# A change to a kernel

A Trainium2 kernel in Tile. Each change is traced through the code before it is run; then its result is given, and at the end why.

## The reference

~~~python
import math
import jax, jax.numpy as jnp
from jax import lax
import numpy as np
D_MODEL = 1024
BATCH = 1
SEQ = 1024
DEPTH = 1
CHUNK = 64
HEAD_DIM = 64
POOL_WINDOWS = (2, 4, 8, 16)
POOL_WIDTH = D_MODEL // 4
POOL_GROUP = POOL_WIDTH // len(POOL_WINDOWS)
DSA_WIDTH = 3 * D_MODEL // 8
DSA_HEADS = DSA_WIDTH // HEAD_DIM
FOX_WIDTH = 3 * D_MODEL // 8
FOX_HEADS = FOX_WIDTH // HEAD_DIM
MIX_WIDTH = POOL_WIDTH + DSA_WIDTH + FOX_WIDTH
IDX_HEADS = 8
IDX_DIM = 32
DSA_TOPK_MAX = 256
DSA_QBLOCK = 32
FOX_QBLOCK = 128
RMS_EPS = 1e-6
IN_SIZES = (
    POOL_WIDTH, POOL_WIDTH,
    DSA_WIDTH, DSA_WIDTH, DSA_WIDTH, DSA_WIDTH,
    IDX_HEADS * IDX_DIM, IDX_DIM, IDX_HEADS,
    FOX_WIDTH, FOX_WIDTH, FOX_WIDTH, FOX_WIDTH,
    FOX_HEADS,
)
IN_COLS = 2 * POOL_WIDTH + 4 * DSA_WIDTH + IDX_HEADS * IDX_DIM + IDX_DIM + IDX_HEADS + 4 * FOX_WIDTH + FOX_HEADS
kernel_name = 'hybrid_pool_dsa_fox_chunk_causal'
def rmsnorm(x, g):
    xf = x.astype(jnp.float32)
    y = xf * lax.rsqrt(jnp.mean(xf * xf, axis=-1, keepdims=True) + RMS_EPS)
    return (y * g.astype(jnp.float32)).astype(x.dtype)
def split_columns(z):
    parts = []
    off = 0
    for n in IN_SIZES:
        parts.append(z[..., off:off + n])
        off += n
    return parts
def pool_mixer(v, w_grp, scale):
    B, L, _ = v.shape
    vf = v.astype(jnp.float32)
    cs = jnp.pad(jnp.cumsum(vf, axis=1), ((0, 0), (1, 0), (0, 0)))
    t = jnp.arange(L)
    outs = []
    for gi, w in enumerate(POOL_WINDOWS):
        sl = slice(gi * POOL_GROUP, (gi + 1) * POOL_GROUP)
        c = cs[:, :, sl]
        lo = jnp.maximum(t + 1 - w, 0)
        win_sum = c[:, t + 1] - c[:, lo]
        cnt = (t + 1 - lo).astype(jnp.float32)[None, :, None]
        outs.append(win_sum / cnt - vf[:, :, sl])
    p = jnp.stack(outs, axis=2).astype(v.dtype)
    y = jnp.einsum('blgc,gcd->blgd', p, w_grp).reshape(B, L, POOL_WIDTH)
    return y * scale
def dsa_mixer(q, k, v, iq, ik, iw, topk):
    B, L, H, dh = q.shape
    n_blocks = L // DSA_QBLOCK
    key_pos = jnp.arange(L)
    sm_scale = 1.0 / math.sqrt(dh)
    gather = jax.vmap(lambda arr, idx: arr[idx])
    def block(bi):
        start = bi * DSA_QBLOCK
        qb = lax.dynamic_slice_in_dim(q, start, DSA_QBLOCK, axis=1)
        iqb = lax.dynamic_slice_in_dim(iq, start, DSA_QBLOCK, axis=1)
        iwb = lax.dynamic_slice_in_dim(iw, start, DSA_QBLOCK, axis=1)
        qpos = start + jnp.arange(DSA_QBLOCK)
        limit = (qpos // CHUNK + 1) * CHUNK
        dots = jnp.einsum('bqhd,bsd->bqhs', iqb, ik).astype(jnp.float32)
        score = jnp.einsum('bqh,bqhs->bqs', iwb.astype(jnp.float32), jax.nn.relu(dots))
        admissible = key_pos[None, None, :] < limit[None, :, None]
        score = jnp.where(admissible, score, -jnp.inf)
        _, sel = lax.top_k(score, topk)
        valid = sel < limit[None, :, None]
        kg = gather(k, sel)
        vg = gather(v, sel)
        s = jnp.einsum('bqhd,bqkhd->bqhk', qb, kg).astype(jnp.float32) * sm_scale
        s = jnp.where(valid[:, :, None, :], s, -jnp.inf)
        p = jax.nn.softmax(s, axis=-1).astype(v.dtype)
        return jnp.einsum('bqhk,bqkhd->bqhd', p, vg)
    o = lax.map(block, jnp.arange(n_blocks))
    return jnp.transpose(o, (1, 0, 2, 3, 4)).reshape(B, L, H, dh)
def fox_mixer(q, k, v, log_f):
    B, L, H, dh = q.shape
    sm_scale = 1.0 / math.sqrt(dh)
    F = jnp.transpose(jnp.cumsum(log_f, axis=1), (0, 2, 1))
    outs = []
    for bi in range(L // FOX_QBLOCK):
        s0 = bi * FOX_QBLOCK
        e = s0 + FOX_QBLOCK
        s = jnp.einsum('bqhd,bkhd->bhqk', q[:, s0:e], k[:, :e]).astype(jnp.float32) * sm_scale
        s = s + F[:, :, s0:e, None] - F[:, :, None, :e]
        mask = jnp.arange(s0, e)[:, None] >= jnp.arange(e)[None, :]
        s = jnp.where(mask[None, None], s, -jnp.inf)
        p = jax.nn.softmax(s, axis=-1).astype(v.dtype)
        outs.append(jnp.einsum('bhqk,bkhd->bqhd', p, v[:, :e]))
    return jnp.concatenate(outs, axis=1)
def setup_inputs(seed: int = 0) -> dict:
    key = jax.random.key(seed)
    ks = jax.random.split(key, 9)
    x = jax.random.normal(ks[0], (BATCH, SEQ, D_MODEL), jnp.float32)
    w_in = jax.random.normal(ks[1], (DEPTH, D_MODEL, IN_COLS), jnp.float32) * D_MODEL ** -0.5
    norm_g = 1.0 + 0.02 * jax.random.normal(ks[2], (DEPTH, D_MODEL), jnp.float32)
    pool_w = jax.random.normal(ks[3], (DEPTH, len(POOL_WINDOWS), POOL_GROUP, POOL_GROUP), jnp.float32) * POOL_GROUP ** -0.5
    pool_scale = 1.0 + 0.1 * jax.random.normal(ks[4], (DEPTH, POOL_WIDTH), jnp.float32)
    fox_bf = 3.0 + 0.5 * jax.random.normal(ks[5], (DEPTH, FOX_HEADS), jnp.float32)
    w_out = jax.random.normal(ks[6], (DEPTH, MIX_WIDTH, D_MODEL), jnp.float32) * MIX_WIDTH ** -0.5
    final_g = 1.0 + 0.02 * jax.random.normal(ks[7], (D_MODEL,), jnp.float32)
    return {'x': x, 'w_in': w_in, 'norm_g': norm_g, 'pool_w': pool_w, 'pool_scale': pool_scale,
            'fox_bf': fox_bf, 'w_out': w_out, 'final_g': final_g}
def reference(x, w_in, norm_g, pool_w, pool_scale, fox_bf, w_out, final_g):
    B, L, _ = x.shape
    topk = min(DSA_TOPK_MAX, L // 4)
    idx_w_scale = IDX_HEADS ** -0.5
    for layer in range(DEPTH):
        h = rmsnorm(x, norm_g[layer])
        z = jnp.einsum('bld,dc->blc', h, w_in[layer])
        (pv, pg, dq, dk, dv, dg, iq, ik, iw, fq, fk, fv, fg, ff) = split_columns(z)
        a_out = pool_mixer(pv, pool_w[layer], pool_scale[layer]) * jax.nn.silu(pg)
        b_o = dsa_mixer(dq.reshape(B, L, DSA_HEADS, HEAD_DIM), dk.reshape(B, L, DSA_HEADS, HEAD_DIM),
                        dv.reshape(B, L, DSA_HEADS, HEAD_DIM), iq.reshape(B, L, IDX_HEADS, IDX_DIM),
                        ik, iw * idx_w_scale, topk)
        b_out = b_o.reshape(B, L, DSA_WIDTH) * jax.nn.silu(dg)
        log_f = jax.nn.log_sigmoid(ff.astype(jnp.float32) + fox_bf[layer].astype(jnp.float32))
        c_o = fox_mixer(fq.reshape(B, L, FOX_HEADS, HEAD_DIM), fk.reshape(B, L, FOX_HEADS, HEAD_DIM),
                        fv.reshape(B, L, FOX_HEADS, HEAD_DIM), log_f)
        c_out = c_o.reshape(B, L, FOX_WIDTH) * jax.nn.silu(fg)
        mixed = jnp.concatenate([a_out, b_out, c_out], axis=-1)
        x = x + jnp.einsum('blc,cd->bld', mixed, w_out[layer])
    return rmsnorm(x, final_g)
_drawn_inputs = setup_inputs
def setup_inputs(seed=0):
    import zlib
    import numpy as np
    out = dict(_drawn_inputs(seed))
    spreads = {}
    factors = {'norm_g': 5.933, 'fox_bf': 4.402, 'final_g': 2.861}
    for name, (base, spread) in spreads.items():
        noise = np.random.default_rng([zlib.crc32(name.encode()), seed]).standard_normal(out[name].shape)
        drawn = base * np.exp(spread * noise) if base else spread * noise
        out[name] = __import__('jax').numpy.asarray(drawn.astype(out[name].dtype))
    for name, factor in factors.items():
        out[name] = (out[name] * factor).astype(out[name].dtype)
    return out
~~~

## The kernel

This version passes the check below. Parts that the changes do not touch are left out, as marked.

~~~python
from contextlib import ExitStack
import concourse.bass as bass
import concourse.tile as tile
from concourse import mybir
from concourse._compat import with_exitstack
import concourse._compat as _compat
def _warn_once_fixed(msg, *args, **kwargs):
    kwargs.pop("level", None)
_compat.warn_once_per_call_stack = _warn_once_fixed
_compat.log.warn_once_per_call_stack = _warn_once_fixed
F32 = mybir.dt.float32
F32R = mybir.dt.float32r
BF = mybir.dt.bfloat16
I32 = mybir.dt.int32
AF = mybir.ActivationFunctionType
OP = mybir.AluOpType
AX = mybir.AxisListType
PSUM = bass.MemoryType.PSUM
DRAM = bass.MemoryType.DRAM
D = 1024
L = 1024
KT = 8
NT = 8
NH = 6
TOPK = 256
EPS = 1e-6
NEG = -1e30
LOW = -3.4028234663852886e38
(PV, PG, DQ, DK, DV, DG, IQ, IK, IW, FQ, FK, FV, FG, FF) = (
    0, 256, 512, 896, 1280, 1664, 2048, 2304, 2336, 2344, 2728, 3112, 3496, 3880)
PE, ACT, DVE, POOL, SP = "PE", "ACT", "DVE", "POOL", "SP"
def f32(ap):
    return ap.bitcast(F32)
class Buf:
    def __init__(self, tag, shape, dt, idx):
        self.tag, self.shape, self.dt, self.idx = tag, shape, dt, idx
        self.ap = None
        self.left = 0
        self.end = 0.0
        self.slot = None
    def __call__(self):
        return self.ap
class Slot:
    def __init__(self, space, off, size):
        self.space, self.off, self.size = space, off, size
        self.free = 0.0
        self.cur = None
        self.over = []
class Tag:
    def __init__(self, name, phase):
        self.name, self.phase = name, phase
        self.slots = []
        self.made = 0
        self.given = 0
        self.low = 0
        self.out = set()
class Op:
    __slots__ = ("eng", "fn", "dur", "pr", "seq", "deps", "bufs", "outs", "end", "left", "bytes", "lag", "tr", "lock")
class Plan:
    SLACK = 0.3
    LAT = {PE: 0.25, ACT: 0.2, DVE: 0.2, POOL: 0.2, SP: 0.1}
    def __init__(self):
        self.tags, self.ops, self.bufs = {}, [], []
        self.last_w, self.readers = {}, {}
        self.seq = 0
        self.spaces = {}
    def tag(self, name, space, size, offs, phase=0):
        t = self.tags.setdefault(name, Tag(name, phase))
        for o in offs:
            t.slots.append(Slot(space, o, size))
    def link(self):
        every = [(t, s) for t in self.tags.values() for s in t.slots]
        for t, s in every:
            s.over = [(t2, s2) for t2, s2 in every if s2 is not s and s2.space == s.space
                      and s2.off < s.off + s.size and s.off < s2.off + s2.size]
    def new(self, tag, shape, dt=F32):
        t = self.tags[tag]
        b = Buf(t, shape, dt, t.made)
        t.made += 1
        return b
    def op(self, eng, fn, dur, r=(), w=(), pr=0.0, nbytes=0, lag=0.0, tr=False, lock=False):
        o = Op()
        o.eng, o.fn, o.dur, o.pr, o.seq, o.bytes, o.lag = eng, fn, dur, pr, self.seq, nbytes, lag
# ... lines 84 to 117 left out
        best, at = None, 0.0
# ... lines 119 to 236 left out
    def emit(self, order):
        for o in order:
            for b in o.bufs:
                if b.ap is None:
                    self.place(b)
            o.fn()
def t_act(n, psum=False, acc=False):
    return (0.052 if psum else 0.094) + n / 1200.0 + (0.193 if acc else 0.0)
def t_dve(n, two=False, acc=False, fast=1):
    return (0.13 if two else 0.07) + n / 960.0 / fast + (0.065 if acc else 0.0) + 0.002
def t_pool(n):
    return 0.1 + n * 2.1 / 960.0
def t_mm(n):
    return 0.0675 if n < 0 else max(n * 0.41667e-3 + 0.0135, 0.107)
@with_exitstack
def tile_trunk(ctx: ExitStack, tc: tile.TileContext, x, w_in, norm_g, pool_w, pool_scale,
# ... lines 253 to 258 left out
    P = Plan()
    KB = 1024
    def lay(space, base, items, phase=0):
        for name, size, n in items:
            P.tag(name, space, size, [base + size * q for q in range(n)], phase)
            base += size * n
        return base
# ... lines 266 to 272 left out
    NC_ = 672
# ... lines 274 to 287 left out
    lay("F", f1 + 9 * KB + 4160, [("pq", 4160, 2), ("pw", KB, 1)], 1)
    lay("F", f1, [("mask", 9 * KB, 1)], 2)
    f3 = lay("F", f1 + 9 * KB, [("P", 2 * KB, 12), ("nf", 4 * KB, 2), ("ot", 2 * KB, 2), ("gt", 2 * KB, 2),
                                ("rx", 2 * KB, 2)], 2)
# ... lines 292 to 303 left out
    FSZ, RSZ = max(f2, f3) + 4160, r3
    P.tag("pv", "F", 4160, [FSZ - 4160, f1 + 9 * KB], 1)
    sb = ctx.enter_context(tc.tile_pool(name="sb", bufs=1))
    pp = ctx.enter_context(tc.tile_pool(name="pp", bufs=1, space=PSUM))
    scr = ctx.enter_context(tc.tile_pool(name="scr", bufs=1, space=DRAM))
    FA = sb.tile([128, FSZ // 4], F32, name="FA")
    RA = sb.tile([128, RSZ // 4], F32R, name="RA")
    P.spaces["F"], P.spaces["R"] = FA, RA
    P.spaces["PS"] = [pp.tile([128, 512], F32, name=f"bank{i}") for i in range(8)]
    def dram(name, shape, dt=F32):
        return scr.tile(shape, dt, name=name)
    def ld(dst, src, nbytes, r=(), w=(), pr=0.0):
        def fn():
            o, i = dst(), src()
            if o.dtype == F32R:
                o = f32(o)
            if i.dtype == F32R:
                i = f32(i)
            nc.sync.dma_start(o, i)
        P.op(SP, fn, 0.6, r, w, pr, nbytes)
    A = lambda fn, n, r, w, pr=0.0, psum=False, acc=False: P.op(ACT, fn, t_act(n, psum, acc), r, w, pr)
    V = lambda fn, n, r, w, pr=0.0, two=False, acc=False, fast=1, lock=None: P.op(
        DVE, fn, t_dve(n, two, acc, fast), r, w, pr, lock=(two or fast > 1) if lock is None else lock)
    G = lambda fn, n, r, w, pr=0.0: P.op(POOL, fn, t_pool(n), r, w, pr, lock=n > 4)
    M = lambda fn, n, r, w, pr=0.0: P.op(PE, fn, t_mm(n), r, w, pr, tr=n < 0)
    PR_NORM, PR_EV, PR_PJ = 0.0, -10.0, 10.0
    PR_DOT, PR_SEL, PR_W, PR_AT = 1.0, 5.0, 1.5, 2.0
    cc = P.new("c", [128, NC_])
    cpos = [0]
    def carve(n, dt=F32):
        w = n if dt != BF else n // 2
        o = cpos[0]
        cpos[0] += w
        assert cpos[0] <= NC_
        k = (cc, "c", o)
        def ap():
            a = cc()[:, o:o + w]
            return a if dt == F32 else a.bitcast(dt)
        return ap, k
    ident, k_ident = carve(128)
    iot, k_iot = carve(128)
    identb, k_identb = carve(128, BF)
    cmask, k_cmask = carve(128)
    half, k_half = carve(1)
    bfb, k_bfb = carve(NH)
    lom, k_lom = carve(1)
    for r, c in ((0, 0.0), (32, -1.0), (64, 0.0), (96, -1.0)):
        G(lambda r=r, c=c: nc.gpsimd.memset(lom()[r:r + 32], c), 1, [], [k_lom])
    xt0 = P.new("xt", [128, D])
    for u in range(2):
        ld(lambda u=u: xt0()[:, u * 512:u * 512 + 512], lambda u=u: x[0:128, u * 512:u * 512 + 512], 262144,
           w=[(xt0, u)], pr=-100)
    G(lambda: nc.gpsimd.iota(iot(), pattern=[[1, 128]], base=0, channel_multiplier=-1,
                             allow_small_or_imprecise_dtypes=True), 128, [], [k_iot])
    V(lambda: nc.vector.tensor_scalar(ident(), iot(), 0.0, None, op0=OP.is_equal), 128, [k_iot], [k_ident], -50)
# ... lines 359 to 365 left out
    ld(lambda: grow()[:, :D], lambda: norm_g[0:1, :], 4096, w=[(grow, 0)], pr=-101)
    G(lambda: nc.gpsimd.memset(grow()[:, D:], 1.0), 60, [], [(grow, 1)], -99)
    for u in range(2):
        P.op(PE, lambda u=u: nc.tensor.matmul(gb[u](), grow()[:, D:], grow()[:, u * 512:u * 512 + 512], start=True,
                                              stop=True), 1.7, [(grow, 0), (grow, 1)], [gb[u]], -99)
    ld(bfb, lambda: bass.AP(tensor=fox_bf.tensor, offset=fox_bf.offset, ap=[[0, 128], [1, NH]]), 3000, w=[k_bfb],
       pr=50)
    G(lambda: nc.gpsimd.memset(half(), -0.5), 1, [], [k_half])
    V(lambda: nc.vector.tensor_scalar(cmask(), iot(), 0.0, NEG, op0=OP.is_gt, op1=OP.mult), 128, [k_iot], [k_cmask],
      20)
    hT = [P.new("hT", [128, 2, KT, 512], F32R) for _ in range(2)]
    def hs(i):
        return hT[i // 4], slice(i % 4 * 128, i % 4 * 128 + 128)
    def split_w(Wh, Wl, src, c0, n, kw, kh, eng=POOL, pr=PR_W, rt="raw"):
        raw = P.new(rt, [128, 4, n])
        s = slice(4 * kh, 4 * kh + 4)
        kk = (kw, "w", kh, c0)
        ld(raw, lambda: src[kh * 512:kh * 512 + 512, c0:c0 + n].rearrange("(k p) c -> p k c", p=128), 512 * n * 4,
           w=[raw], pr=pr)
        A(lambda: nc.scalar.activation(Wh()[:, s, :], raw(), AF.Copy), 4 * n, [raw], [kk + ("h",)], pr)
        P.op(eng, lambda: (nc.gpsimd if eng == POOL else nc.vector).tensor_tensor(
            Wl()[:, s, :], raw(), f32(Wh()[:, s, :]), op=OP.subtract),
            t_pool(4 * n) if eng == POOL else t_dve(4 * n, True), [raw, kk + ("h",)], [kk + ("l",)], pr)
    def wkeys(kw, kh, cols):
        return [(kw, "w", kh, c, t) for c in cols for t in "hl"]
    def chunk(cols, pr=PR_W, engs=None, rts=None):
        W = P.new("Wt", [128, 2, KT, 384], F32R)
# ... lines 393 to 403 left out
    def mm3(p, n, a_h, a_l, b_h, b_l, keys, pr, first, last):
        def one(fa, fb, st, sp):
            M(lambda: nc.tensor.matmul(p()[:, :n], fa(), fb(), start=st, stop=sp), n, keys, [p], pr)
        one(a_h, b_h, first, False)
        one(a_h, b_l, False, False)
        one(a_l, b_h, False, last)
    def tokproj(i, W, pr):
        Wt, n, starts = W
        p = P.new("pj", [128, 512])
        H, t = hs(i)
        for k in range(KT):
            mm3(p, n, lambda k=k: H()[:, 0, k, t], lambda k=k: H()[:, 1, k, t],
                lambda k=k: Wt()[:, 0, k, :n], lambda k=k: Wt()[:, 1, k, :n],
                [(H, i, k // 4, "h"), (H, i, k // 4, "l")] + wkeys(Wt, k // 4, starts), pr, k == 0, k == KT - 1)
        return p
    def rstd(ss, k_ss, pr, more=0):
# ... lines 420 to 423 left out
        for e in range(1, more + 1):
            V(lambda e=e: nc.vector.scalar_tensor_tensor(v(), ss()[:, e:e + 1], 1.0 / D, v(), op0=OP.mult, op1=OP.add),
              1, [k_ss[e], (b, 0)], [(b, 0)], pr, two=True)
        P.op(POOL, lambda: nc.gpsimd.tensor_tensor(r0(), v(), half(), op=OP.pow), 0.5, [(b, 0), k_half], [(b, 1)], pr)
        V(lambda: nc.vector.tensor_scalar(a(), v(), -0.5, None, op0=OP.mult), 1, [(b, 0)], [(b, 2)], pr)
        V(lambda: nc.vector.tensor_scalar(a(), a(), r0(), r0(), op0=OP.mult, op1=OP.mult), 1, [(b, 1), (b, 2)],
# ... lines 430 to 433 left out
    def norm(i):
        pr = PR_NORM + i * 0.01
# ... lines 436 to 456 left out
        for u in range(2):
# ... lines 458 to 465 left out
            V(lambda p=p, u=u, hh=hh, H=H, t=t: nc.vector.tensor_tensor(
                H()[:, 1, 4 * u:4 * u + 4, t], p(), f32(hh()), op=OP.subtract),
              512, [p, (H, i, u, "h")], [(H, i, u, "l")], pr)
    KI = P.new("KI", [128, L], F32R)
    FFA, k_FFA = carve(NT * NH)
    SC = {i: P.new(f"sc{i}", [128, (i + 1) * 128]) for i in range(2, NT)}
    iwb, _ = carve(NT * 8)
    Z = {}
    def idx_proj(i, W):
        pr = PR_NORM + i * 0.01 + 0.005
        p = tokproj(i, W, pr)
        zo = 0 if i > 1 else 256
        z = P.new("z", [128, 302]) if i > 1 else P.new("zs", [128, 46])
        Z[i] = z
        A(lambda: nc.scalar.activation(z(), p()[:, zo:302], AF.Copy), 302 - zo, [p], [z], pr, psum=True)
        G(lambda: nc.gpsimd.tensor_tensor(FFA()[:, i * NH:i * NH + NH], z()[:, 296 - zo:302 - zo], bfb(), op=OP.add), 6,
          [z, k_bfb], [(cc, "ff", i)], pr + 0.5)
        G(lambda: nc.gpsimd.tensor_scalar(iwb()[:, 8 * i:8 * i + 8], z()[:, 288 - zo:296 - zo], 8.0 ** -0.5, None,
                                          op0=OP.mult), 8, [z], [(cc, "iw", i)], pr + 0.5)
    def rep(i, h0, n, pr):
        zt = P.new("zt", [128, 1, 128])
        z0 = 0 if i > 1 else 8
        G(lambda: nc.gpsimd.tensor_copy(
            zt()[:, :n, :].rearrange("p h (a b) -> p h a b", b=32),
            Z[i]()[:, 32 * (h0 - z0):32 * (h0 - z0 + n)].rearrange("p (h b) -> p h b", b=32)[:, :, None, :]
            .to_broadcast([128, n, 4, 32])), 61 * n, [Z[i]], [zt], pr)
        return zt
    def idx_k(i):
        pr = PR_NORM + i * 0.01 + 0.006
        zt = rep(i, 8, 1, pr)
        pk = P.new("pn", [128, 512])
        M(lambda: nc.tensor.transpose(pk()[:, :128], zt()[:, 0, :], ident()), -128, [zt, k_ident], [pk], pr)
        kk = lambda: KI()[:, i * 128:i * 128 + 128]
        A(lambda: nc.scalar.activation(kk(), pk()[:, :128], AF.Copy), 128, [pk], [(KI, i)], pr, psum=True)
        V(lambda: nc.vector.scalar_tensor_tensor(kk(), f32(kk()), lom(), pk()[:, :128], op0=OP.mult, op1=OP.add), 128,
          [pk, (KI, i), k_lom], [(KI, i)], pr)
    def idx_tile(i):
        pr = PR_DOT + i * 0.01
        QI = P.new("QI", [128, 8, 128], F32R)
# ... lines 505 to 509 left out
        A(lambda: nc.scalar.activation(qn()[:, 0], pq(), AF.Copy), 256, [pq], [(qn, 0)], pr, psum=True)
        V(lambda: nc.vector.tensor_tensor(qn()[:, 1], pq(), f32(qn()[:, 0]), op=OP.subtract), 256, [pq, (qn, 0)],
          [(qn, 1)], pr)
        d = dram(f"qi{i}", [2, 2, 128, 128])
# ... lines 514 to 520 left out
        for c in range(0, n, 512):
# ... lines 522 to 524 left out
            for h in range(8):
# ... lines 526 to 533 left out
                if h == 0:
                    V(lambda rl=rl, w=w, acc=acc, wc=wc: nc.vector.tensor_scalar(acc(), rl()[:, :w], wc(), None,
                                                                                 op0=OP.mult), w,
                      [rl, (cc, "iw", i)], [ka], pr, two=True, fast=2)
                else:
                    V(lambda rl=rl, w=w, acc=acc, wc=wc: nc.vector.scalar_tensor_tensor(
                        acc(), rl()[:, :w], wc(), acc(), op0=OP.mult, op1=OP.add), w, [rl, (cc, "iw", i), ka], [ka],
                      pr, two=True)
        G(lambda: nc.gpsimd.memset(SC[i]()[0:64, n - 64:n], LOW), 32,
          [], [(SC[i], c) for c in range(0, n, 512)], pr)
    def sck(i):
        return [(SC[i], c) for c in range(0, (i + 1) * 128, 512)]
    nf_d = dram("nf_d", [NH, L])
    def forget():
        pr = PR_DOT
        N = NT * NH
# ... lines 550 to 584 left out
    def vtile(p, Vb, pr):
        pv = lambda: p()[:, :384].rearrange("p (a b c) -> p a b c", b=2, c=64)
        vv = lambda: Vb().rearrange("p (a b c) -> p a b c", b=4, c=64)
        A(lambda: nc.scalar.activation(vv()[:, :, 0:4:3, :], pv(), AF.Copy), 384, [p], [(Vb, "h")], pr, psum=True)
        V(lambda: nc.vector.tensor_tensor(vv()[:, :, 1:3, :], pv(), f32(vv()[:, :, 0:4:3, :]), op=OP.subtract), 384,
          [p, (Vb, "h")], [(Vb, "l")], pr)
    def fvproj(i, W):
        p = tokproj(i, W, PR_PJ)
        Vf[i] = P.new("V", [128, NH * 128], F32R)
        vtile(p, Vf[i], PR_EV)
    vd_d = [dram(f"vd{i}", [128, NH * 128]) for i in range(NT)]
    def dvproj(i, W):
        p = tokproj(i, W, PR_PJ)
        t = P.new("Vt", [128, NH * 128], F32R)
        vtile(p, t, PR_EV)
        ld(lambda: vd_d[i], t, 393216, r=[(t, "h"), (t, "l")], w=[("vd", i)], pr=PR_EV)
    def load_vd(i):
        Vd[i] = P.new("V", [128, NH * 128], F32R)
        ld(Vd[i], lambda: vd_d[i], 393216, r=[("vd", i)], w=[(Vd[i], "h"), (Vd[i], "l")], pr=PR_AT)
    def chan_w(col):
        Wh = P.new("Wh", [128, KT, 128], F32R)
        Wl = P.new("Wl", [128, KT, 128], F32R)
        for kh in range(2):
            raw = P.new("raw", [128, 4, 128])
            s = slice(4 * kh, 4 * kh + 4)
            ld(raw, lambda kh=kh: w_in[kh * 512:kh * 512 + 512, col:col + 128].rearrange("(k p) c -> p k c", p=128),
               262144, w=[raw], pr=PR_W)
            A(lambda raw=raw, s=s: nc.scalar.activation(Wh()[:, s, :], raw(), AF.Copy), 512, [raw], [(Wh, kh)], PR_W)
            G(lambda raw=raw, s=s: nc.gpsimd.tensor_tensor(Wl()[:, s, :], raw(), f32(Wh()[:, s, :]), op=OP.subtract),
              512, [raw, (Wh, kh)], [(Wl, kh)], PR_W)
        return Wh, Wl
    def chan_mm(W, u, then, pr=PR_PJ):
        Wh, Wl = W
        p = P.new("pj", [128, 512])
        H = hT[u]
        for k in range(KT):
            hk = [(H, i, k // 4, c) for i in range(4 * u, 4 * u + 4) for c in "hl"]
            kw = [(Wh, k // 4), (Wl, k // 4)]
            mm3(p, 512, lambda k=k: Wh()[:, k, :], lambda k=k: Wl()[:, k, :],
                lambda k=k: H()[:, 0, k, :], lambda k=k: H()[:, 1, k, :], hk + kw, pr, k == 0, k == KT - 1)
        then(u, p)
    def chan(*parts):
        W = [chan_w(col) for col, _ in parts]
        for u in range(2):
            for w, (_, then) in zip(W, parts):
                chan_mm(w, u, then)
    QKD = {}
    def qkproj(kind, col, pair, scale):
        def then(u, p):
            hl = P.new("n", [128, 2, 512], F32R)
            A(lambda: nc.scalar.activation(hl()[:, 0], p(), AF.Copy, scale=scale), 512, [p], [(hl, 0)], PR_EV, psum=True)
            V(lambda: nc.vector.scalar_tensor_tensor(hl()[:, 1], p(), scale, f32(hl()[:, 0]), op0=OP.mult,
                                                     op1=OP.subtract), 512, [p, (hl, 0)], [(hl, 1)], PR_EV)
            d = dram(f"qk_{kind}{pair}{u}", [2, 128, 512])
            QKD[kind, pair, u] = d
            ld(lambda: d.rearrange("l p c -> p l c"), hl, 524288, r=[(hl, 0), (hl, 1)], w=[("qk", kind, pair, u)],
               pr=PR_EV)
        return col + pair * 128, then
    GT = {}
    def gate(kind, col, j):
        def then(u, p):
            th = P.new("th", [128, 512])
            A(lambda: nc.scalar.activation(th(), p(), AF.Tanh, scale=0.5), 512, [p], [th], PR_EV, psum=True)
            g = th
            V(lambda: nc.vector.scalar_tensor_tensor(g(), th(), 1.0, p(), op0=OP.add, op1=OP.mult), 512, [p, th], [g],
              PR_EV)
            d = dram(f"gt_{kind}{j}{u}", [128, 512])
            GT[kind, j, u] = d
            ld(lambda: d, g, 262144, r=[g], w=[("gt", kind, j, u)], pr=PR_EV)
        return col + j * 128, then
    maskb = P.new("mask", [128, 4608], BF)
    moff = [sum(128 * (j + 1) for j in range(i)) for i in range(NT)]
    mask = [lambda i=i: maskb()[:, moff[i]:moff[i] + (i + 1) * 128] for i in range(NT)]
    def search(tiles, on_act):
        nq, a = len(tiles), "s"
        t0, _ = carve(nq)
        cn, _ = carve(nq)
        ths, _ = carve(nq)
        mi, _ = carve(nq)
        sp = P.new("sp", [128, 2, nq])
        th, nx = (lambda j=j: sp()[:, j, :] for j in range(2))
        k = lambda nm, c=None: (cc, "s" + a, nm, c)
        for c, i in enumerate(tiles):
            n = (i + 1) * 128
            G(lambda c=c, i=i, n=n: nc.gpsimd.memset(ths()[:, c:c + 1],
                                                     float(n - (2 * TOPK if i in on_act else TOPK)) + 0.5), 1, [],
              [k("ths")], 0)
        pr = PR_SEL
        kth, kx = ((sp, j) for j in range(2))
        kmi = k("mi")
        V(lambda: nc.vector.tensor_copy(th(), ths()), nq, [k("ths")], [kth], pr)
        def count(t, kt):
            for c, i in sorted(enumerate(tiles), key=lambda x: x[1] not in on_act):
                n = (i + 1) * 128
                s = (lambda: 0.0) if t is None else (lambda c=c: t()[:, c:c + 1])
                if i in on_act:
                    jk = P.new("jka", [128, n], BF)
                    P.op(ACT, lambda c=c, i=i, jk=jk, s=s: nc.scalar.activation(jk(), SC[i](), AF.Sign, bias=s(), scale=-1.0,
                                                                         accum_out=cn()[:, c:c + 1]), t_act(n, acc=True) + 0.12,
                      sck(i) + kt, [jk, k("cn", c)], pr)
                else:
                    jk = P.new("jkv", [128, n], BF)
                    V(lambda c=c, i=i, jk=jk, s=s: nc.vector.tensor_scalar(jk(), SC[i](), s(), None, op0=OP.is_lt,
                                                                           op1=OP.add, accum_out=cn()[:, c:c + 1]), n,
                      sck(i) + kt, [jk, k("cn", c)], pr, acc=True)
        kcn = [k("cn", c) for c in range(nq)]
        i32 = lambda ap: ap.bitcast(I32)
        count(None, [])
        V(lambda: nc.vector.tensor_tensor(i32(mi()), cn(), th(), op=OP.is_gt), nq, kcn + [kth], [kmi], pr)
        V(lambda: nc.vector.tensor_scalar(i32(mi()), i32(mi()), -1.0, None, op0=OP.mult), nq, [kmi], [kmi], pr)
        V(lambda: nc.vector.tensor_scalar(i32(t0()), i32(mi()), 1 << 30, None, op0=OP.bitwise_xor), nq, [kmi],
          [k("t0")], pr)
        kc = k("t0")
        for b in range(30, -1, -1):
            count(t0, [kc])
            V(lambda b=b: nc.vector.tensor_scalar(i32(nx()), i32(t0()), (1 << b) >> 1, None, op0=OP.bitwise_xor), nq,
              [kc], [kx], pr)
            V(lambda: nc.vector.tensor_tensor(i32(mi()), cn(), th(), op=OP.is_gt), nq, kcn + [kth], [kmi], pr)
            V(lambda b=b: nc.vector.scalar_tensor_tensor(i32(t0()), i32(mi()), b, i32(nx()), op0=OP.logical_shift_left,
                                                         op1=OP.bitwise_xor), nq, [kmi, kx], [kc], pr)
        return t0, kc, cn, a
    def finish(tiles, on_act, t, kt, cn, a):
        pr = PR_SEL
        v = nc.vector
        na = len(on_act)
        nz, knz = carve(na)
        ta = lambda: t()[:, :na]
        V(lambda: v.tensor_scalar(nz().bitcast(I32), ta().bitcast(I32), 0x7fffffff, None, op0=OP.bitwise_and), na,
          [kt], [knz], pr)
        V(lambda: v.tensor_scalar(nz(), nz(), 2.0 ** -126, None, op0=OP.is_ge), na, [knz], [knz], pr)
        V(lambda: v.tensor_tensor(ta(), ta(), nz(), op=OP.mult), na, [kt, knz], [kt], pr)
        for c, i in sorted(enumerate(tiles), key=lambda x: x[1]):
            fix = i in on_act
            n = (i + 1) * 128
            tc_ = lambda c=c: t()[:, c:c + 1]
            cg = lambda c=c: cn()[:, c:c + 1]
            kcg = (cc, "s" + a, "cn", c)
            g = P.new("rl", [128, n], BF)
            S = SC[i]
            def gt():
                V(lambda g=g, S=S, tc_=tc_, cg=cg: v.tensor_scalar(g(), S(), tc_(), None, op0=OP.is_gt, op1=OP.add,
                                                                   accum_out=cg()), n, sck(i) + [kt], [g, kcg], pr,
                  acc=True)
            gt()
            if fix:
                up, kup = carve(1)
                se, kse = carve(1)
                V(lambda up=up, tc_=tc_: v.tensor_scalar(up().bitcast(I32), tc_().bitcast(I32), 0x7fffffff, None,
                                                         op0=OP.bitwise_and), 1, [kt], [kup], pr)
                V(lambda up=up, tc_=tc_: v.scalar_tensor_tensor(up(), up(), 2.0 ** -24 + 2.0 ** -47, tc_(),
                                                                op0=OP.mult, op1=OP.add), 1, [kt, kup], [kup], pr)
                V(lambda se=se, cg=cg: v.tensor_scalar(se(), cg(), TOPK - 0.5, None, op0=OP.is_gt), 1, [kcg], [kse],
                  pr)
                V(lambda up=up, se=se: v.tensor_tensor(up(), up(), se(), op=OP.mult), 1, [kup, kse], [kup], pr)
                V(lambda se=se: v.tensor_scalar(se(), se(), -1.0, 1.0, op0=OP.mult, op1=OP.add), 1, [kse], [kse], pr)
                V(lambda se=se, up=up, tc_=tc_: v.scalar_tensor_tensor(tc_(), tc_(), se(), up(), op0=OP.mult,
                                                                       op1=OP.add), 1, [kt, kse, kup], [kt], pr)
                gt()
            nd, knd = carve(1)
            V(lambda nd=nd, cg=cg: v.tensor_scalar(nd(), cg(), -1.0, float(TOPK), op0=OP.mult, op1=OP.add), 1, [kcg],
              [knd], pr)
            eq = P.new("rl", [128, n], BF)
            V(lambda eq=eq, S=S, tc_=tc_: v.tensor_scalar(eq(), S(), tc_(), None, op0=OP.is_equal), n, sck(i) + [kt],
              [eq], pr, fast=2)
            V(lambda eq=eq, S=S: v.tensor_tensor_scan(S(), eq(), eq(), 0.0, op0=OP.add, op1=OP.max), 2 * n, [eq],
              sck(i), pr)
            V(lambda eq=eq, S=S, nd=nd: v.scalar_tensor_tensor(eq(), S(), nd(), eq(), op0=OP.is_le, op1=OP.mult), n,
              sck(i) + [knd, eq], [eq], pr, two=True)
            V(lambda eq=eq, g=g: v.scalar_tensor_tensor(g(), eq(), 1.0, g(), op0=OP.subtract, op1=OP.add), n, [eq, g],
              [g], pr, two=True)
            V(lambda g=g, i=i: v.tensor_scalar(mask[i](), g(), -NEG, None, op0=OP.mult), n, [g], [(maskb, i)], pr,
              fast=4)
    def small_masks():
        for i in range(2):
            G(lambda i=i: nc.gpsimd.memset(mask[i](), 0.0), 64, [], [(maskb, i)], PR_SEL)
            G(lambda i=i: nc.gpsimd.memset(mask[i]()[0:64, i * 128 + 64:i * 128 + 128], NEG), 32, [], [(maskb, i)],
              PR_SEL)
    mix_d = [dram(f"mix{g}", [KT, 128, 512]) for g in range(2)]
    def load_k(kind, pair, u, pr):
        d = QKD[kind, pair, u]
        k = P.new("ks", [128, 2, 512], F32R)
        for e in range(2):
            ld(lambda e=e: k()[64 * e:64 * e + 64], lambda e=e: bass.AP(
                tensor=d.tensor, offset=d.offset + e * 65536, ap=[[512, 64], [32768, 2], [1, 512]]), 262144,
               [("qk", kind, pair, u)], [(k, e)], pr)
        return k
    def load_q(kind, pair, u, pr):
        d = QKD[kind, pair, u]
        q = P.new("q", [128, 4, 512], F32R)
        for e in range(2):
            ld(lambda e=e: q()[64 * e:64 * e + 64], lambda: bass.AP(
                tensor=d.tensor, offset=d.offset, ap=[[512, 64], [32768, 4], [1, 512]]), 524288,
               [("qk", kind, pair, u)], [(q, e)], pr)
        return q
    unit_no = [0]
    def attend(kind, pair, VV):
        ks = []
        for g in range(2):
            ks.append(load_k(kind + "k", pair, g, PR_AT + (unit_no[0] + 1) * 0.01))
            unit(kind, pair, g, ks, VV)
    def unit(kind, pair, g, ks, VV):
        fox = kind == "f"
        unit_no[0] += 1
        pr0 = PR_AT + unit_no[0] * 0.01
        q = load_q(kind + "q", pair, g, pr0)
        sm = P.new("sm", [128, 4, 2, 2])
        os = []
        for hd in range(2):
            pr = pr0 + hd * 0.004
            h = 2 * pair + hd
            w = (g + 1) * 512
            if fox:
                nf = P.new("nf", [128, L])
                ld(lambda nf=nf: nf()[:, :w], lambda h=h: bass.AP(tensor=nf_d.tensor, offset=nf_d.offset + h * L,
                                                                  ap=[[0, 128], [1, w]]), 512 * w, ["nf_d"],
                   [(nf, b) for b in range(4 * g + 4)], pr)
            mx = P.new("mx", [128, 4, 2])
            nm = P.new("nm", [128, 4])
            Ps = []
            for j in range(3, -1, -1):
                t = 4 * g + j
                Ps.insert(0, [])
                for u in range(g + 1):
                    n = min(512, (t + 1) * 128 - u * 512)
                    Pt = P.new("P", [128, 512])
                    Ps[0].append(Pt)
                    s = P.new("s", [128, 512])
                    dg = fox and u == g
                    k = ks[u]
                    kk = [(k, e) for e in range(2)] + [(q, e) for e in range(2)]
                    M(lambda s=s, k=k, n=n, j=j, hd=hd: nc.tensor.matmul(
                        s()[:, :n], q()[:, hd, j * 128:j * 128 + 128], k()[:, hd, :n], start=True, stop=False),
                      n, kk, [s], pr)
                    M(lambda s=s, k=k, n=n, j=j, hd=hd: nc.tensor.matmul(
                        s()[:, :n], q()[:, 2 + hd, j * 128:j * 128 + 128], k()[:, hd, :n],
                        start=False, stop=True), n, kk, [s], pr)
                    if dg:
                        G(lambda nf=nf, t=t: nc.gpsimd.tensor_tensor(
                            nf()[:, t * 128:t * 128 + 128], nf()[:, t * 128:t * 128 + 128], cmask(), op=OP.add), 128,
                          [(nf, t), k_cmask], [(nf, t)], pr)
                    bias = nf if fox else mask[t]
                    V(lambda s=s, Pt=Pt, n=n, u=u, j=j, mx=mx, bias=bias: nc.vector.tensor_tensor_reduce(
                        Pt()[:, :n], s()[:, :n], bias()[:, u * 512:u * 512 + n], 1.0, LOW,
                        OP.add, OP.max, mx()[:, j, u:u + 1]), n,
                      [s] + ([(nf, b) for b in range(4 * u, min(4 * u + 4, t + 1))] if fox else [(maskb, t)]),
                      [Pt, (mx, j, u)], pr)
            km = [(mx, j, u) for j in range(4) for u in range(g + 1)]
            V(lambda mx=mx, nm=nm: nc.vector.tensor_reduce(nm(), mx()[:, :, :g + 1], axis=AX.X, op=OP.max,
                                                           negate=True), 8, km, [nm], pr)
            for j in range(4):
                for u in range(g + 1):
                    n = min(512, (4 * g + j + 1) * 128 - u * 512)
                    A(lambda Pt=Ps[j][u], n=n, j=j, u=u, hd=hd, nm=nm: nc.scalar.activation(
                        Pt()[:, :n], Pt()[:, :n], AF.Exp, bias=nm()[:, j:j + 1], accum_out=sm()[:, j, hd, u:u + 1]),
                      n, [Ps[j][u], nm], [Ps[j][u], (sm, j, hd, u)], pr, acc=True)
            o = P.new("o", [128, 512])
            os.append(o)
            nkb = 4 * g + 4
            v = lambda kb, h=h: VV[kb]()[:, h * 128:h * 128 + 128]
            for kbs in [(kb,) for kb in range(nkb - 2)] + [(nkb - 2, nkb - 1)]:
                pt = P.new("pt", [128, 512])
                cols = []
                for kb in kbs:
                    j0 = max(0, kb - 4 * g)
                    d = 256 if kb == nkb - 1 else 0
                    cols.append((kb, j0, slice(j0 * 128 - d, 512 - d)))
                    for j in range(j0, 4):
                        M(lambda pt=pt, j=j, d=d, Pt=Ps[j][kb // 4], c=kb % 4 * 128: nc.tensor.transpose(
                            pt()[:, j * 128 - d:j * 128 - d + 128], Pt()[:, c:c + 128], ident()), -128,
                          [Ps[j][kb // 4], k_ident], [pt], pr)
                ph = P.new("ph", [128, 512], F32R)
                pl = P.new("pl", [128, 512], F32R)
                c = slice(min(x.start for _, _, x in cols), 512)
                n = 512 - c.start
                A(lambda ph=ph, pt=pt, c=c: nc.scalar.activation(ph()[:, c], pt()[:, c], AF.Copy), n, [pt], [ph],
                  pr, psum=True)
                V(lambda ph=ph, pl=pl, pt=pt, c=c: nc.vector.tensor_tensor(pl()[:, c], pt()[:, c], f32(ph()[:, c]),
                                                                           op=OP.subtract), n, [pt, ph], [pl], pr)
                for kb, j0, c in cols:
                    kv = [(VV[kb], "h"), (VV[kb], "l")]
                    M(lambda o=o, v=v, ph=ph, c=c, j0=j0, kb=kb: nc.tensor.matmul(
                        o()[:, j0 * 128:], v(kb), ph()[:, c], start=(kb == 0), stop=False), 512 - j0 * 128, kv + [ph], [o],
                      pr)
                for kb, j0, c in cols:
                    kv = [(VV[kb], "h"), (VV[kb], "l")]
                    M(lambda o=o, v=v, pl=pl, c=c, j0=j0, kb=kb, nkb=nkb: nc.tensor.matmul(
                        o()[:, j0 * 128:], v(kb), pl()[:, c], start=False, stop=(kb == nkb - 1)), 512 - j0 * 128,
                      kv + [pl], [o], pr)
        pr = pr0 + 0.005
# ... lines 874 to 894 left out
        for hd in range(2):
            a, b = (slice(0, 64), slice(64, 128)) if hd == 0 else (slice(64, 128), slice(0, 64))
            A(lambda hd=hd, a=a, b=b: nc.scalar.activation(ot()[a], os[hd]()[b], AF.Copy, scale=0.5), 512,
              [os[hd]], [(ot, hd)], pr0 + 0.004, psum=True)
            V(lambda hd=hd, a=a: nc.vector.scalar_tensor_tensor(ot()[a], os[hd]()[a], 0.5, ot()[a], op0=OP.mult,
                                                                op1=OP.add), 512, [os[hd], (ot, hd)], [(ot, hd)],
              pr0 + 0.004)
        ko = [(ot, 0), (ot, 1)]
        G(lambda: nc.gpsimd.tensor_tensor(ot(), ot(), gt(), op=OP.mult), 512, ko + [gt], ko, pr)
        G(lambda: nc.gpsimd.tensor_tensor(ot(), ot(), rx(), op=OP.mult), 512, ko + [(rx, 0), (rx, 1)], ko, pr)
        kt = (2 if kind == "d" else 5) + pair
        ld(lambda: mix_d[g][kt], ot, 262144, ko, [("mix", kt, g)], pr)
    def pool_setup():
        pr = PR_SEL
        wcol, kwc = carve(2)
        for m in range(2):
            for s in range(2):
                G(lambda m=m, s=s: nc.gpsimd.memset(wcol()[s * 64:s * 64 + 64, m:m + 1], float(2 << (2 * m + s))), 1,
                  [], [kwc], pr)
        rcol, krc = carve(2)
        V(lambda: nc.vector.reciprocal(rcol(), wcol()), 16, [kwc], [krc], pr)
        ic, kic = carve(32)
        for m in range(2):
            G(lambda m=m: nc.gpsimd.iota(ic()[:, 16 * m:16 * m + 16], pattern=[[1, 16]], base=1, channel_multiplier=0,
                                         allow_small_or_imprecise_dtypes=True), 16, [], [kic], pr)
            V(lambda m=m: nc.vector.tensor_scalar(ic()[:, 16 * m:16 * m + 16], ic()[:, 16 * m:16 * m + 16],
                                                  wcol()[:, m:m + 1], None, op0=OP.min), 16, [kic, kwc], [kic], pr)
        V(lambda: nc.vector.reciprocal(ic(), ic()), 256, [kic], [kic], pr)
        psc, kps = carve(2)
        ld(psc, lambda: pool_scale[0].rearrange("(m p) -> p m", p=128), 1024, w=[kps], pr=pr)
        V(lambda: nc.vector.tensor_scalar(psc(), psc(), 0.5, None, op0=OP.mult), 2, [kps], [kps], pr)
        pw = P.new("pw", [128, 2, 128])
        G(lambda: nc.gpsimd.memset(pw(), 0.0), 128, [], [pw], pr)
        for gi in range(4):
            s = (gi % 2) * 64
            ld(lambda s=s, gi=gi: pw()[s:s + 64, gi // 2, s:s + 64], lambda gi=gi: pool_w[0, gi], 16384, w=[pw], pr=pr)
        return (rcol, krc), (ic, kic), (psc, kps), pw
    def pool_tile(m, consts):
        (rcol, krc), (ic, kic), (psc, kps), pw = consts
        pr = PR_DOT + 0.5
        W = 16 + L
        v, s1, s2 = P.new("pv", [128, W]), P.new("pq", [128, W]), P.new("pq", [128, W])
        for tl in (v, s1, s2):
            G(lambda tl=tl: nc.gpsimd.memset(tl()[:, :16], 0.0), 8, [], [(tl, "z")], pr)
        def then(u, p):
            A(lambda: nc.scalar.activation(v()[:, 16 + u * 512:16 + u * 512 + 512], p(), AF.Copy), 512, [p],
              [(v, u)], PR_EV, psum=True)
        chan((PV + m * 128, then))
        kv = [(v, 0), (v, 1), (v, "z")]
        def add(dst, src, sh, r0, r1):
            ksrc = kv if src is v else [(src, "d"), (src, "z")]
            G(lambda: nc.gpsimd.tensor_tensor(dst()[r0:r1, 16:], src()[r0:r1, 16:], src()[r0:r1, 16 - sh:W - sh],
                                              op=OP.add), 800, ksrc, [(dst, "d")], pr)
        def cp():
            G(lambda: nc.gpsimd.tensor_copy(s2()[0:64, 16:], s1()[0:64, 16:]), 412, [(s1, "d")], [(s2, "d")], pr)
        add(s1, v, 1, 0, 128)
        if m == 0:
# ... lines 952 to 959 left out
        V(lambda: nc.vector.scalar_tensor_tensor(pm(), s2()[:, 16:], rcol()[:, m:m + 1], v()[:, 16:], op0=OP.mult,
                                                 op1=OP.subtract), 1024, kv + [(s2, "d"), krc], kp, pr, two=True)
        V(lambda: nc.vector.tensor_tensor(pm()[:, :16], s2()[:, 16:32], ic()[:, 16 * m:16 * m + 16], op=OP.mult), 16,
          [(s2, "d"), kic] + kp, kp, pr)
        V(lambda: nc.vector.tensor_tensor(pm()[:, :16], pm()[:, :16], v()[:, 16:32], op=OP.subtract), 16, kv + kp, kp,
          pr)
        for u in range(2):
# ... lines 967 to 974 left out
    def load_wo():
        n = [0]
        WO = [P.new("WO", [128, 2, KT, 512], F32R) for _ in range(2)]
        for c in range(8):
            for kh in range(2):
# ... lines 980 to 987 left out
                A(lambda raw=raw, s=s, W=W, ws=ws: nc.scalar.activation(W()[:, 0, s, ws], raw(), AF.Copy), 512, [raw],
                  [(W, c % 4, kh, "h")], pr)
                eng, te = ((nc.gpsimd, t_pool(512)) if (c + kh) % 2 else (nc.vector, t_dve(512, True)))
                P.op(POOL if (c + kh) % 2 else DVE,
                     lambda raw=raw, s=s, W=W, ws=ws, eng=eng: eng.tensor_tensor(W()[:, 1, s, ws], raw(),
                                                                            f32(W()[:, 0, s, ws]), op=OP.subtract),
                     te, [raw, (W, c % 4, kh, "h")], [(W, c % 4, kh, "l")], pr)
        return WO
    def outproj(i, WO, fgb):
        pr = PR_PJ + i * 0.01
# ... lines 998 to 1004 left out
        A(lambda: nc.scalar.activation(mh(), m(), AF.Copy), 1024, km, [mh], pr)
        G(lambda: nc.gpsimd.tensor_tensor(ml(), m(), f32(mh()), op=OP.subtract), 1024, km + [mh], [ml], pr)
        y = P.new("y", [128, D])
        xr = P.new("xr", [128, D])
# ... lines 1009 to 1011 left out
        for e, (c0, n) in enumerate(segs):
# ... lines 1013 to 1019 left out
            V(lambda p=p, c=c, n=n: nc.vector.tensor_tensor(y()[:, c], p()[:, :n], xr()[:, c], op=OP.add), n,
              [p, (xr, e)], [(y, e)], PR_EV, two=False)
        ss = P.new("ss", [128, 3])
        ky = [(y, e) for e in range(len(segs))]
        if last:
            yg = P.new("y", [128, D])
            kg = [(yg, e) for e in range(3)]
            for e, (c0, n) in enumerate(segs):
# ... lines 1028 to 1030 left out
                mul = G if e == 0 else V
                eng = nc.gpsimd if e == 0 else nc.vector
                mul(lambda c=c, eng=eng: eng.tensor_tensor(yg()[:, c], y()[:, c], fgb()[:, c], op=OP.mult), n,
                    [ky[e], fgb], [kg[e]], pr)
# ... lines 1035 to 1038 left out
        if last:
            A(lambda: nc.scalar.activation(yg()[:, 0:416], yg()[:, 0:416], AF.Copy, scale=r()), 416, [kg[0], kr],
              [(yg, 3)], pr)
            P.op(ACT, lambda: nc.scalar.dma_start(out[i * 128:i * 128 + 128, 0:416], yg()[:, 0:416]), 0.1, [(yg, 3)], [],
                 pr)
            V(lambda: nc.vector.tensor_scalar(yg()[:, 416:], yg()[:, 416:], r(), None, op0=OP.mult), 608, kg + [kr],
              [(yg, 4)], pr, fast=2)
            ld(lambda: out[i * 128:i * 128 + 128, 416:], lambda: yg()[:, 416:], 311296, [(yg, 4)], [], pr)
        else:
            V(lambda: nc.vector.scalar_tensor_tensor(y(), y(), r(), fgb(), op0=OP.mult, op1=OP.mult), 1024,
              ky + [kr, fgb], ky, pr, two=True)
            ld(lambda: out[i * 128:i * 128 + 128, :], y, 524288, ky, [], pr)
    Wi = chunk([(IQ, 256), (IK, 40), (FF, 6)], -1, ((DVE, POOL), (DVE, DVE), (POOL, POOL), (POOL, POOL)),
# ... lines 1052 to 1091 left out
    WO = load_wo()
    fgb = P.new("fgb", [128, D])
    ld(fgb, lambda: bass.AP(tensor=final_g.tensor, offset=final_g.offset, ap=[[0, 128], [1, D]]), 524288, w=[fgb],
       pr=PR_PJ)
# ... lines 1096 to 1101 left out
_INS = ["x", "w_in", "norm_g", "pool_w", "pool_scale", "fox_bf", "w_out", "final_g"]
def kernel(**inputs):
# ... lines 1104 to 1108 left out
    for name in _INS:
        a = np.ascontiguousarray(inputs[name])
        arrays[f"in_{name}_dram"] = a
        args.append(nc.dram_tensor(f"in_{name}_dram", a.shape, mybir.dt.from_np(a.dtype),
                                   kind="ExternalInput").ap())
    args.append(nc.dram_tensor("out_0_dram", (1, L, D), F32, kind="ExternalOutput").ap())
# ... lines 1115 to 1119 left out
~~~

## The check

Each version is built for the chip and then run in the instruction-level simulator with its race detector on. The run must end, and the outputs must be finite and agree with the reference within bounds. A version can fail by a data race, a semaphore race, a deadlock, NaN or inf, wrong values, a read of memory that it has not written, or a refusal by the build. The simulator fills memory that was never written with NaN and refuses most reads of bytes that still belong to an earlier tile. Tile gives a tile its slot at its first write; tiles of one tag take their slots in the order in which the code first writes them, while other ready work may be reordered; a deadlock over slots is found when the kernel is built.

## Change 1, to the kernel above

~~~diff
--- before.py
+++ after.py
@@ -709,6 +709,8 @@
         na = len(on_act)
         nz, knz = carve(na)
         ta = lambda: t()[:, :na]
+        nb, knb = carve(1)
+        G(lambda: nc.gpsimd.memset(nb(), -2.0 ** 100), 1, [], [knb], pr)
         V(lambda: v.tensor_scalar(nz().bitcast(I32), ta().bitcast(I32), 0x7fffffff, None, op0=OP.bitwise_and), na,
           [kt], [knz], pr)
         V(lambda: v.tensor_scalar(nz(), nz(), 2.0 ** -126, None, op0=OP.is_ge), na, [knz], [knz], pr)
@@ -731,14 +733,14 @@
                 se, kse = carve(1)
                 V(lambda up=up, tc_=tc_: v.tensor_scalar(up().bitcast(I32), tc_().bitcast(I32), 0x7fffffff, None,
                                                          op0=OP.bitwise_and), 1, [kt], [kup], pr)
-                V(lambda up=up, tc_=tc_: v.scalar_tensor_tensor(up(), up(), 2.0 ** -24 + 2.0 ** -47, tc_(),
-                                                                op0=OP.mult, op1=OP.add), 1, [kt, kup], [kup], pr)
+                V(lambda up=up, tc_=tc_: v.tensor_scalar(up(), up(), 2.0 ** -24 + 2.0 ** -47, tc_(),
+                                                         op0=OP.mult, op1=OP.add), 1, [kt, kup], [kup], pr)
                 V(lambda se=se, cg=cg: v.tensor_scalar(se(), cg(), TOPK - 0.5, None, op0=OP.is_gt), 1, [kcg], [kse],
                   pr)
-                V(lambda up=up, se=se: v.tensor_tensor(up(), up(), se(), op=OP.mult), 1, [kup, kse], [kup], pr)
+                V(lambda up=up, se=se: v.tensor_scalar(up(), up(), se(), None, op0=OP.mult), 1, [kup, kse], [kup], pr)
                 V(lambda se=se: v.tensor_scalar(se(), se(), -1.0, 1.0, op0=OP.mult, op1=OP.add), 1, [kse], [kse], pr)
-                V(lambda se=se, up=up, tc_=tc_: v.scalar_tensor_tensor(tc_(), tc_(), se(), up(), op0=OP.mult,
-                                                                       op1=OP.add), 1, [kt, kse, kup], [kt], pr)
+                V(lambda se=se, up=up, tc_=tc_: v.tensor_scalar(tc_(), tc_(), se(), up(), op0=OP.mult,
+                                                                 op1=OP.add), 1, [kt, kse, kup], [kt], pr)
                 gt()
             nd, knd = carve(1)
             V(lambda nd=nd, cg=cg: v.tensor_scalar(nd(), cg(), -1.0, float(TOPK), op0=OP.mult, op1=OP.add), 1, [kcg],
@@ -750,10 +752,9 @@
               sck(i), pr)
             V(lambda eq=eq, S=S, nd=nd: v.scalar_tensor_tensor(eq(), S(), nd(), eq(), op0=OP.is_le, op1=OP.mult), n,
               sck(i) + [knd, eq], [eq], pr, two=True)
-            V(lambda eq=eq, g=g: v.scalar_tensor_tensor(g(), eq(), 1.0, g(), op0=OP.subtract, op1=OP.add), n, [eq, g],
-              [g], pr, two=True)
-            V(lambda g=g, i=i: v.tensor_scalar(mask[i](), g(), -NEG, None, op0=OP.mult), n, [g], [(maskb, i)], pr,
-              fast=4)
+            A(lambda g=g: nc.scalar.activation(g(), g(), AF.Identity, bias=nb(), scale=2.0 ** 100), n, [g, knb], [g], pr)
+            V(lambda eq=eq, g=g, i=i: v.scalar_tensor_tensor(mask[i](), eq(), 2.0 ** 100, g(), op0=OP.mult, op1=OP.add), n,
+              [eq, g], [(maskb, i)], pr, two=True)
     def small_masks():
         for i in range(2):
             G(lambda i=i: nc.gpsimd.memset(mask[i](), 0.0), 64, [], [(maskb, i)], PR_SEL)
~~~

### Trace

1. The hunks in order.
 - Hunk 1 (`finish`, top): `nb, knb = carve(1)` takes one more fp32 column of `cc`, and a POOL memset sets it to -2^100.
 - Hunk 2 (inside `if fix`): three [128,1] DVE ops change from `scalar_tensor_tensor`/`tensor_tensor` to `tensor_scalar` with pointer scalars. They touch `up`, `se` and `tc_()`.
 - Hunk 3 (end of the loop): the DVE combine of `eq` and `g`, and the DVE multiply by 1e30, become an ACT `Identity` in place on `g` and a DVE `scalar_tensor_tensor` writing `mask[i]()`. Tags touched are `rl` (`g`, `eq`), `mask` and, through `nb`, `c`. No PSUM and no hand-written semaphore is touched.

2. Hunk 1, space. `carve` asserts `cpos[0] <= NC_`, with `NC_ = 672`. Printed carves before the change:
 - ident 128, iot 128, identb 64 (256 bytes of bf16 = 64 words), cmask 128, half 1, bfb 6, lom 1: 456.
 - FFA 48 and iwb 64: 568.
 - `search` over at most six tiles (`SC` covers 2..7): 4 x 6 = 24, giving 592.
 - `pool_setup`: 2 + 2 + 32 + 2 = 38, giving 630.
 - `finish`: `nd` six times gives 636, then `nz` na and `up`/`se` 2·na. With na = 3 that is 645; with na = 6 it is 654.
 
 One more column gives 646 to 655, under 672. Lines of `forget` and a few others are left out and could carve more, so the total is not fully formed. The printed sum leaves at least 17 columns, and one is taken. The `cc` buffer itself is `[128, NC_]` and does not grow.

3. Hunk 1, who writes `nb` before the first read? `G(lambda: nc.gpsimd.memset(nb(), -2.0 ** 100), 1, [], [knb], pr)` is created before the loop, and the ACT op lists `[g, knb]` among its reads. The key is `(cc, "c", o)`, the same object on both sides. The op list therefore records the write before the read, and Tile derives the semaphore from the accesses to `FA`. Is the closure variable rebound? In `finish` the names assigned later are `up`, `se`, `nd`, `g`, `eq`, `n`, `fix`; `nb` is never reassigned. POOL writes SBUF only, which is legal.

4. Hunk 2, first op. Old: (`up` · c) + `tc_()`, c = 2^-24 + 2^-47. New: `tensor_scalar(up(), up(), c, tc_(), op0=OP.mult, op1=OP.add)`, the same (in op0 s1) op1 s2. Suspicion: is one immediate beside one pointer legal? The Trainium skill says a scalar operand is an fp32 immediate or a [P,1] operand, and its same-dtype condition binds two pointers only. Here there is one fp32 pointer. c = 2^-24(1 + 2^-23) is exact in fp32. Both forms compute in fp32, so the nudged threshold is unchanged.

5. Hunk 2, second and third ops. `tensor_scalar(up(), up(), se(), None, op0=OP.mult)` gives up·se, as before. `tensor_scalar(tc_(), tc_(), se(), up(), op0=OP.mult, op1=OP.add)` gives tc·se + up. Trial with se = 1 (count too high): at its turn up = nudged value, se has become 1·(-1)+1 = 0, and tc = 0 + nudged. Trial with se = 0: up = 0, se becomes 1, tc stays. This matches the old arithmetic. Both pointers are fp32, so the shared dtype is kept; `up` was bitcast to int32 only for the AND.

6. Stale pointer scalar? The Trainium skill warns that on VectorE a [P,1] value produced by one op and used as the next op's scalar operand is read stale without a semaphore. `se` is written directly before the op that takes it as a pointer, and `up` shortly before, so the window exists. Tile tracks every access and supplies the waits; nothing here is inside a critical section. The existing line `tensor_scalar(a(), a(), r0(), r0(), ...)` takes pointers in both scalar places, and `count(t0, [kc])` reads the freshly written `t0` as the first one, so those argument places are tracked operands. Closed. Start partitions are all 0, so the quadrant hang rule is not met either.

7. Plan keys in hunk 2 remain `[kt, kup]`, `[kup, kse]`, `[kt, kse, kup]`; no read is unlisted. The following `gt()` reads `tc_` under `kt`, written by the third op.

8. Hunk 3, arithmetic. Before it, `g` is 1 where S > t, else 0, and `eq` is 1 where a tie is kept within `nd`, else 0. ACT computes 2^100·g - 2^100:
 - g = 1: 0 exactly.
 - g = 0: -2^100, a power of two and exact in bf16.
 
 Then `eq`·2^100 + `g`:
 - g was 1, eq 0: 0.
 - g was 0, eq 1: 2^100 - 2^100 = 0.
 - both 0: -2^100 = -1.27e30.
 - both 1 cannot happen, since > and == on one threshold exclude each other. Does the scan overwrite S between them? The scan writes `S()` after both comparisons have been issued against the score, with `sck(i)` as its write key, so both come from the same S.
 
 2^100 is finite in fp32 and bf16; no product overflows.

9. Does the mask's new magnitude matter? `unit` adds it to the score, takes a maximum, and exponentiates with the negated maximum. Every query row of tiles 2 to 7 keeps 256 keys, so the row maximum over its `u` blocks is an ordinary score, and exp of about -1.27e30 is 0. A block wholly masked gives a partial maximum near -1.27e30, still above `LOW`. Tiles 0 and 1 keep `NEG` from `small_masks`; rows never mix tiles.

10. Is the ACT operand legal? `bias=nb()` is an fp32 [128,1] pointer, the form already used with `bias=nm()[:, j:j + 1]`; `scale` is an immediate. The skill lists identity among the cheap functions in every table set and gives out = func(scale·in + bias), with one rounding, so a set miss does not arise. In-place bf16 in SBUF is legal.

11. Ordering across engines in hunk 3. `g` is written by DVE in `gt()`, and for a `fix` tile written again by the second `gt()`. The ACT op is created after both, reads and writes `g`; the last DVE op reads `[eq, g]`. Could ACT run before the second `gt()`? The second is an earlier write under the key `g`, and Tile sees the same bytes. The mask write keeps `(maskb, i)`, read by `unit`.

12. Slots of `rl`. `g` and `eq` were already live together; now `eq` lives until the mask op instead of one op earlier, and `g` ends at the same op as before. For tile 2 (n = 384, 768 bytes), tile 5 (1536) and tile 7 (2048) the shapes are unchanged. A next `g` waits only for ops that need no newer `rl` buffer, so no cycle arises. `slot_for` and `schedule` are left out; the requests made of them have the same number and size.

13. Weighing. The value path is exact, all keys are complete, and operands are legal. The riskiest new access is the ACT read of `nb` and `g`, closed by `[g, knb]` with the memset's `[knb]`. The residue is the unseen part of the `carve` total. The forecast is a pass.

Verdict before the run: it passes the check (chance of passing: 89 in 100).

### Result

The version passed the check. It also gave the right result on a Trainium2 chip.

## Why change 1 passed

A near version gave wrong values:

~~~text
output 0 (1, 1024, 1024): relative error 4.074e-02 (under 2e-2 is asked for); farthest at (0, 688, 882): -0.06957705318927765 for 4.838732719421387
~~~

From that version to this one:

~~~diff
--- before.py
+++ after.py
@@ -711,5 +711,5 @@
         ta = lambda: t()[:, :na]
         nb, knb = carve(1)
-        G(lambda: nc.gpsimd.memset(nb(), NEG), 1, [], [knb], pr)
+        G(lambda: nc.gpsimd.memset(nb(), -2.0 ** 100), 1, [], [knb], pr)
         V(lambda: v.tensor_scalar(nz().bitcast(I32), ta().bitcast(I32), 0x7fffffff, None, op0=OP.bitwise_and), na,
           [kt], [knz], pr)
@@ -753,6 +753,6 @@
             V(lambda eq=eq, S=S, nd=nd: v.scalar_tensor_tensor(eq(), S(), nd(), eq(), op0=OP.is_le, op1=OP.mult), n,
               sck(i) + [knd, eq], [eq], pr, two=True)
-            A(lambda g=g: nc.scalar.activation(g(), g(), AF.Identity, bias=nb(), scale=-NEG), n, [g, knb], [g], pr)
-            V(lambda eq=eq, g=g, i=i: v.scalar_tensor_tensor(mask[i](), eq(), -NEG, g(), op0=OP.mult, op1=OP.add), n,
+            A(lambda g=g: nc.scalar.activation(g(), g(), AF.Identity, bias=nb(), scale=2.0 ** 100), n, [g, knb], [g], pr)
+            V(lambda eq=eq, g=g, i=i: v.scalar_tensor_tensor(mask[i](), eq(), 2.0 ** 100, g(), op0=OP.mult, op1=OP.add), n,
               [eq, g], [(maskb, i)], pr, two=True)
     def small_masks():
~~~

The riskiest place is a key at the threshold that is kept: `g` is 0 and `eq` is 1, so two large terms must cancel. ACT stores scale·g + bias into `g`, a `P.new("rl", [128, n], BF)` tile, so the bias is rounded to bf16. The DVE op then adds `eq`·constant in fp32, the VectorE compute type on the Trainium skill's page. The mask is 0 only if the constant survives bf16. `-2.0 ** 100` is a power of two, so it does, and the sum is exactly 0.

The near version used `NEG` and `-NEG` there. 1e30 is about 1.57772·2^99; the nearest bf16 value is 202/128 = 1.578125·2^99. The sum is then about -2.6e26 instead of 0. That key gets weight 0 after the exp, so a row loses each kept threshold key, normally the 256th of 256. The outputs stay finite, which fits `relative error 4.074e-02` and a farthest point at token 688, in tile 5, one of the searched tiles. The differing lines are exactly the constants, so the tie is firm; the residue itself is computed here, not run.

The old code combined 0 and 1 first and scaled last, so nothing large had to cancel. The deciding rule comes from the code's dtypes and number format.

The trace in hindsight. Step 8 decided it: "-2^100, a power of two and exact in bf16", followed by the case 2^100 - 2^100 = 0. That is the property the near version lacks.

Step 3 is false in "the names assigned later are `up`, `se`, `nd`, `g`, `eq`, `n`, `fix`": `S`, `tc_`, `cg`, `kcg`, `gt`, `kup`, `kse` and `knd` are assigned too. None is `nb`, so its conclusion stands.

The carve sum recounts to 646 for `na` = 3 and 655 for `na` = 6, with 17 columns then free. It rested on the left-out part of `forget` and others, and on six tiles in one search; step 12 leaned on the unseen `schedule` and `slot_for`. The pass settles both doubts, and the chip run gave the right result.

To carry over. When a 0/1 mask is rebuilt by cancelling a large constant through a bf16 tile, check that the constant is exact in bf16, and work out the both-terms case with the rounded value.
